# A change to a kernel

A Trainium2 kernel in raw Bass. Each change is traced through the code before it is run; then its result is given, and at the end why.

## The inputs

From the reference program:

~~~python
D_MODEL = 1024
BATCH = 1
SEQ = 512
DEPTH = 1
DEC_BATCH = 8
DEC_SEQ = 8
PAST_LEN = 4096
PAGE_SIZE = 128
D_MIX = D_MODEL
D_A = D_MIX // 2
D_B = D_MIX - D_A
GROUP_DIM = 64
N_GROUPS_A = D_A // GROUP_DIM
N_GROUPS_B = D_B // GROUP_DIM
CONV_A = 3
CONV_B = 31
IN_COLS = 3 * D_A + 2 * D_B
N_EXPERT_GROUPS = 4
EXPERTS_PER_GROUP = 8
N_EXPERTS = N_EXPERT_GROUPS * EXPERTS_PER_GROUP
TOP_K_FINE = 2
D_EXPERT = D_MODEL // 4
RMS_EPS = 1e-6
LN_EPS = 1e-5
kernel_name = "hymba_conv_hier_moe_step"
_drawn_inputs = setup_inputs
def setup_inputs(seed: int = 0) -> dict:
    key = jax.random.key(seed)
    ks = jax.random.split(key, 24)
    f32 = jnp.float32
    nrm = lambda k, shape, s: jax.random.normal(k, shape, f32) * s
    return {
        "x_prompt": nrm(ks[0], (BATCH, SEQ, D_MODEL), 1.0),
        "x_sample": nrm(ks[1], (DEC_BATCH, DEC_SEQ, D_MODEL), 1.0),
        "state_conv_a": nrm(ks[2], (DEPTH, DEC_BATCH, CONV_A - 1, D_A), 1.0),
        "state_conv_b": nrm(ks[3], (DEPTH, DEC_BATCH, CONV_B - 1, D_B), 1.0),
        "g_mix": 1.0 + nrm(ks[4], (DEPTH, D_MODEL), 0.02),
        "w_in": nrm(ks[5], (DEPTH, D_MODEL, IN_COLS), D_MODEL ** -0.5),
        "conv_a_w": nrm(ks[6], (DEPTH, CONV_A, D_A), CONV_A ** -0.5),
        "conv_b_w": nrm(ks[7], (DEPTH, CONV_B, D_B), CONV_B ** -0.5),
        "conv_b_bias": nrm(ks[8], (DEPTH, D_B), 0.02),
        "ln_g": 1.0 + nrm(ks[9], (DEPTH, D_B), 0.02),
        "ln_b": nrm(ks[10], (DEPTH, D_B), 0.02),
        "w_out": nrm(ks[11], (DEPTH, D_MIX, D_MODEL), D_MIX ** -0.5),
        "g_ffn": 1.0 + nrm(ks[12], (DEPTH, D_MODEL), 0.02),
        "w_coarse": nrm(ks[13], (DEPTH, D_MODEL, N_EXPERT_GROUPS), D_MODEL ** -0.5),
        "b_coarse": nrm(ks[14], (DEPTH, N_EXPERT_GROUPS), 0.01),
        "w_fine": nrm(ks[15], (DEPTH, N_EXPERT_GROUPS, D_MODEL, EXPERTS_PER_GROUP), D_MODEL ** -0.5),
        "b_fine": nrm(ks[16], (DEPTH, N_EXPERT_GROUPS, EXPERTS_PER_GROUP), 0.01),
        "w_gate": nrm(ks[17], (DEPTH, N_EXPERTS, D_MODEL, D_EXPERT), D_MODEL ** -0.5),
        "w_up": nrm(ks[18], (DEPTH, N_EXPERTS, D_MODEL, D_EXPERT), D_MODEL ** -0.5),
        "w_down": nrm(ks[19], (DEPTH, N_EXPERTS, D_EXPERT, D_MODEL), D_EXPERT ** -0.5),
        "g_final": 1.0 + nrm(ks[20], (D_MODEL,), 0.02),
    }
def setup_inputs(seed=0):
    import zlib
    import numpy as np
    out = dict(_drawn_inputs(seed))
    spreads = {}
    factors = {'conv_b_bias': 3.144,
     'ln_g': 8.981,
     'ln_b': 3.759,
     'b_coarse': 11.549,
     'b_fine': 13.663,
     'g_final': 25.722,
     'g_ffn': 3.09}
    for name, (base, spread) in spreads.items():
        noise = np.random.default_rng([zlib.crc32(name.encode()), seed]).standard_normal(out[name].shape)
        drawn = base * np.exp(spread * noise) if base else spread * noise
        out[name] = __import__('jax').numpy.asarray(drawn.astype(out[name].dtype))
    for name, factor in factors.items():
        out[name] = (out[name] * factor).astype(out[name].dtype)
    return out
~~~

## The kernel

This version passes the check below. Parts that the changes do not touch are left out, as marked.

~~~python
import concourse.bass as bass
from concourse import mybir
from contextlib import ExitStack
D = 1024
P = 128
KC = D // P
SEQ = 512
NS, SL = 8, 8
NTOK = SEQ + NS * SL
NT = (NTOK + P - 1) // P
TROWS = [min(P, NTOK - t * P) for t in range(NT)]
HALF = NTOK // 2
DA = 512
CC = DA // P
KA, KB = 3, 31
HA, HB = KA - 1, KB - 1
UA = HA + SEQ + NS * (HA + SL)
UB = HB + SEQ + NS * (HB + SL)
SA, SB = HA + SEQ, HB + SEQ
WA, WB = HA + SL, HB + SL
NG, EG = 4, 8
NE = NG * EG
F = 256
T = 64
NSLOT = 6
NPAIR = NE // 2
NBLK = NPAIR + NE + (2 * NTOK - NE * (T // 2 + 1)) // T
NIDX = NBLK + 4
PAD = 2048
QR = NS * HB // 2
XN_DVE = 4
RMS_EPS, LN_EPS = 1e-6, 1e-5
def build_step(nc, a, out):
    fp32, bf16 = mybir.dt.float32, mybir.dt.bfloat16
    i32, u32 = mybir.dt.int32, mybir.dt.uint32
    ALU = mybir.AluOpType
    ACT = mybir.ActivationFunctionType
    AX = mybir.AxisListType
    y_prompt, y_sample, na_p, nb_p, na_s, nb_s = out
    ctx = ExitStack()
    with ctx:
        def sb(name, shape, dt=fp32):
            return ctx.enter_context(nc.sbuf_tensor(name, shape, dt))
        def sem(name):
            return ctx.enter_context(nc.semaphore(name))
        h2_dram = nc.dram_tensor("h2_rows", (NTOK, D), fp32, kind="Internal").ap()
        y_dram = nc.dram_tensor("y_rows", (2 * NTOK, D), fp32, kind="Internal").ap()
        y_half = y_dram.rearrange("r (h d) -> (r h) d", h=2)
        PART = KC * F
        RX = sb("region_x", [P, NT * D])
        RH = sb("region_h", [P, NT * D])
        RW = sb("region_w", [P, 5 * KC * DA])
# ... lines 53 to 59 left out
        SEC = KC * DA
        sec = {n: RW[:, i * SEC:(i + 1) * SEC].rearrange("p (k n) -> p k n", k=KC)
               for i, n in enumerate(["vb", "gb", "c", "va", "b"])}
        w_out_sb = RW[:, 0:2 * SEC].rearrange("p (k n) -> p k n", k=KC)
        places = [(SLOT0, 0, SLOT0, 2 * PART),
                  (RW, 2 * SEC, RW, 2 * SEC + 2 * PART), (RW, 2 * SEC + 3 * PART, RW, 2 * SEC + 5 * PART),
                  (RW, 0, RW, 2 * PART), (z_t, 0, RW, 3 * PART),
                  (RX, D, ub_t, D)]
        slot_gu = [reg[:, lo:lo + 2 * PART] for reg, lo, _, _ in places]
        slot_dn = [reg[:, lo:lo + PART] for _, _, reg, lo in places]
        ub = ub_t[:, :].rearrange("p (c n) -> p c n", c=CC)
        ua = ua_t[:, :].rearrange("p (c n) -> p c n", c=CC)
# ... lines 72 to 91 left out
        yg = [[(SLOT0 if k == 0 else RW)[:, t * D:(t + 1) * D] for t in range(NT)] for k in range(2)]
        ident = sb("ident", [P, P])
        lnmean = sb("lnmean", [P, P])
        before = sb("before", [P, P], bf16)
        onesb = sb("onesb", [P, P], bf16)
        pst = sb("pst", [P, DA])
        prow = pst[0:KB + KA + 3, :]
        grow = sb("grow", [KC, P])
        par = sb("par", [P, CC * (KB + KA + 3)])
        gmix = sb("gmix", [P, KC])
        sa_rows = sb("sa_rows", [NS * HA, DA])
        sb_rows = sb("sb_rows", [P, 2 * DA])
        st_b = sb_rows
        xrow = sb_rows[0:T, :]
        st_p = pst
        hist_b = sb("hist_b", [P, CC * NS * HB])[:, :].rearrange("p (c n) -> p c n", c=CC)
        hist_a = sb("hist_a", [P, CC * NS * HA])[:, :].rearrange("p (c n) -> p c n", c=CC)
        wr = sb("wr", [P, KC * (NG + NE)])
        rbias = sb("rbias", [P, NG + NE])
        small = sb("small", [P, 64])
        lg = sb("lg", [P, NT * (NG + NE)])
        RTW = 900
# ... lines 114 to 122 left out
        PAIRS, ODD, LASTP = NE + 1, NE + 2, NE + 3
        eps_rms, eps_ln = small[:, 60:61], small[:, 61:62]
        carry = sb("carry", [P, 4])[:, :]
        NCON = 19 + 2 * CC
        NP = KB + KA + 3
        parv = par[:, :].rearrange("p (c n) -> p c n", c=CC)
        def wB(c, j):
            return parv[:, c, j:j + 1]
        def wA(c, j):
            return parv[:, c, KB + j:KB + j + 1]
        ps = [ctx.enter_context(nc.psum_tensor(f"bank{i}", [P, 512], fp32)) for i in range(8)]
# ... lines 134 to 136 left out
        s_rp = sem("s_rp")
        s_w = {n: sem(f"s_w_{n}") for n in ["vb", "gb", "c", "va", "b"]}
        s_w0 = sem("s_w0")
        s_wout = sem("s_wout")
        s_xr = sem("s_xr")
# ... lines 142 to 149 left out
        s_xT = sem("s_xT")
        s_hT = sem("s_hT")
        s_rstd1 = sem("s_rstd1")
        s_gT = sem("s_gT")
        s_pT = sem("s_pT")
        s_pe_par = sem("s_pe_par")
        s_chunk = sem("s_chunk")
# ... lines 157 to 170 left out
        s_zb = sem("s_zb")
        s_hist = sem("s_hist")
        s_histc = sem("s_histc")
        s_packb = sem("s_packb")
# ... lines 175 to 216 left out
        s_out = sem("s_out")
        at = [0]
        def col(n):
            at[0] += n
            return rt[:, at[0] - n:at[0]]
        iota32, iotaq, rplace = col(NE), col(NBLK), col(P + T)
        row_hi, row_lo = col(2 * NT), col(2 * NT)
# ... lines 224 to 229 left out
        eid2 = col(2 * NT).rearrange("p (t k) -> p t k", k=2)
        e4, fsel, oh4, pick, dlt = col(NG * NT), col(EG * NT), col(NG), col(NE), col(NT)
        mark = col(2)
        low32, sgn, sgnq, lower = col(2 * NT), col(2 * NT), col(2 * NT), col(2 * NT)
        rankf, rplf = col(2 * NT), col(2 * NT)
        blkf = col(2 * NT)
        assert at[0] <= RTW
        ati = [0]
        def coli(n):
            ati[0] += n
            return rti[:, ati[0] - n:ati[0]]
        ranki, rpl, qrel = coli(2 * NT), coli(2 * NT), coli(2 * NT)
        pari = rtu[:, 0:2 * NT]
        counti, nbi = coli(NE), coli(16 + NE)
        nblki, pairi, parti, rowi = coli(1), coli(1), coli(1), coli(2 * NT)
        PL = P + T
        ohr = ua_t[:, 0:2 * NT * PL].bitcast(bf16).rearrange("p (h i r) -> p h i r", h=2, i=2 * NT)
        ohe = ua_t[:, 2 * NT * PL:2 * NT * PL + 2 * NT * NE].rearrange("p (i e) -> p i e", e=NE)
        ohq = z_t[:, 2 * PART:2 * PART + NT * NBLK].bitcast(bf16).rearrange("p (i q) -> p i q", i=2 * NT)
        vrow, vtok, vge = [z_t[:, 2 * PART + (NT + i) * NBLK:2 * PART + (NT + i + 1) * NBLK] for i in range(3)]
        def two(v, t):
            return v[:, 2 * t:2 * t + 2]
        def ranks(t):
            bank = 6 + min(t, NT - 1) % 2
            return ps[bank][:, 64 + t * NE:64 + (t + 1) * NE]
        def place_rows(engine, t):
            for i in (2 * t, 2 * t + 1):
                for h, part in enumerate((row_hi, row_lo)):
                    ins = engine.tensor_scalar(ohr[:, h, i, :], rplace, rplf[:, i:i + 1], part[:, i:i + 1],
                                               ALU.is_equal, ALU.mult)
            return ins
        lgv = lg[:, :].rearrange("p (t n) -> p t n", t=NT)
        wrv = wr[:, :].rearrange("p (k n) -> p k n", k=KC)
        def sample(ap, start, width, lo, n):
            return ap[:, start:start + NS * width].rearrange("p (s w) -> p s w", s=NS)[:, :, lo:lo + n]
        block = ctx.enter_context(nc.Block())
        @block.sync
        def _(sp):
            xp, xs = a["x_prompt"][0], a["x_sample"].rearrange("s l d -> (s l) d")
            def rows_of(t):
                return xp[t * P:(t + 1) * P, :] if t < NT - 1 else xs[:, :]
            def load_x(t):
                sp.dma_start(x_in[0:TROWS[t], t, :], rows_of(t)).then_inc(s_x[t], 16)
            for t in range(NT):
                load_x(t)
            hb = a["state_conv_b"][0].rearrange("s j c -> (s j) c")
            for i in range(2):
                sp.dma_start(sb_rows[0:QR, i * DA:(i + 1) * DA], hb[i * QR:(i + 1) * QR, :]).then_inc(s_par, 16)
            cols = {"b": 0, "c": 1, "va": 2, "vb": 3, "gb": 4}
            w_in = a["w_in"][0].rearrange("(k p) n -> p k n", p=P)
            for lo, hi, done in ((0, KC // 2, s_w0), (KC // 2, KC, s_w["vb"])):
                sp.dma_start(sec["vb"][:, lo:hi, :], w_in[:, lo:hi, cols["vb"] * DA:(cols["vb"] + 1) * DA]).then_inc(done, 16)
            for n in ("gb", "c", "va", "b"):
                sp.dma_start(sec[n], w_in[:, :, cols[n] * DA:(cols[n] + 1) * DA]).then_inc(s_w[n], 16)
            parts = (a["w_gate"][0].rearrange("e (p k) f -> p e (k f)", k=KC),
                     a["w_up"][0].rearrange("e (p k) f -> p e (k f)", k=KC),
                     a["w_down"][0].rearrange("e (p c) d -> p e (c d)", c=F // P))
            def load_part(i, part, e):
                dst = slot_dn[i] if part == 2 else slot_gu[i][:, part * PART:(part + 1) * PART]
                sp.dma_start(dst, parts[part][:, bass.ds(e, 1), :].rearrange("p e n -> p (e n)"))\
                  .then_inc(s_wexp[i][part], 16)
            def load_expert(i, e):
                for part in range(3):
                    load_part(i, part, e)
            for part in range(2):
                load_part(0, part, 0)
            sp.dma_start(wrv[:, :, 0:NG], a["w_coarse"][0].rearrange("(k p) g -> p k g", p=P)).then_inc(s_rp, 16)
            for g in range(NG):
                sp.dma_start(wrv[:, :, NG + g * EG:NG + (g + 1) * EG],
                             a["w_fine"][0, g].rearrange("(k p) e -> p k e", p=P)).then_inc(s_rp, 16)
            sp.dma_start(rbias[:, 0:NG], a["b_coarse"].to_broadcast([P, NG])).then_inc(s_rp, 16)
            sp.dma_start(rbias[:, NG:NG + NE],
                         a["b_fine"].rearrange("l g e -> l (g e)").to_broadcast([P, NE])).then_inc(s_rp, 16)
            sp.wait_ge(s_chunk, 2 * CC)
            sp.dma_start(w_out_sb, a["w_out"][0].rearrange("(k p) n -> p k n", p=P)).then_inc(s_wout, 16)
            sp.wait_ge(s_chunk, 5 * CC)
            for t in range(NT):
                sp.dma_start(x1[0:TROWS[t], t, :], rows_of(t)).then_inc(s_xr, 16)
            sp.wait_ge(s_cb, 1)
            load_part(0, 2, 0)
            load_expert(1, 1)
            load_expert(2, 2)
            sp.wait_ge(s_za, CC)
            sp.wait_ge(s_zn, CC)
            load_part(5, 1, 5)
            load_part(5, 2, 5)
            sp.wait_ge(s_o, NT)
            load_expert(3, 3)
            sp.wait_ge(s_h2, NT)
            load_part(4, 0, 4)
            load_part(4, 1, 4)
            load_part(4, 2, 4)
            for i in range(2):
                sp.wait_ge(s_h2d[i], 16 * ((NT + 1 - i) // 2))
            sp.wait_ge(s_h2t, NT)
            sp.wait_ge(s_gath[0], 16)
            load_part(5, 0, 5)
            sp.wait_ge(s_tab, 1)
            def reload(it, i):
                last = sp.value_load(bound[0:1, bass.ds(it * NSLOT + (i + 1 - NSLOT), 1)],
                                     min_val=1, max_val=NBLK)
                for part in range(3):
                    if part == 0:
                        sp.wait_ge(s_gu, last)
                    if part == 2:
                        sp.wait_ge(s_down, last)
                    load_part(i, part, it * NSLOT + i)
# ... lines 337 to 348 left out
                      .then_inc(s_yg[k][t], 16)
            for t in range(NT):
                dst = y_prompt[0, t * P:(t + 1) * P, :] if t < NT - 1 else y_sample.rearrange("s l d -> (s l) d")
                sp.wait_ge(s_norm[t], 1)
                sp.dma_start(dst, x1[0:TROWS[t], t, :]).then_inc(s_out, 16)
            sp.wait_ge(s_hout, 16 * 5)
            sp.wait_ge(s_out, 16 * NT)
        @block.scalar
        def _(act):
            def rms(at, n, t, squared, done):
                act.wait_ge(squared, t + 1)
                nc.scalar.activation(small[0:n, at + 24 + t:at + 25 + t], small[0:n, at + t:at + t + 1], ACT.Sqrt,
                                     scale=1.0 / D, bias=eps_rms[0:n, :]).then_inc(done, 1)
            act.dma_start(grow[:, :], a["g_mix"][0].rearrange("(k p) -> k p", p=P)).then_inc(s_gmix, 16)
            r = 0
            for name, n in (("conv_b_w", KB), ("conv_a_w", KA)):
                act.dma_start(prow[r:r + n, :], a[name][0]).then_inc(s_par, 16)
                r += n
            for name in ("conv_b_bias", "ln_g", "ln_b"):
                act.dma_start(prow[r:r + 1, :], a[name]).then_inc(s_par, 16)
                r += 1
            act.dma_start(sa_rows[:, :], a["state_conv_a"][0].rearrange("s j c -> (s j) c")).then_inc(s_par, 16)
            act.wait_ge(s_eps, 1)
            nc.scalar.activation(small[:, 62:63], eps_rms, ACT.Sqrt)
            act.wait_ge(s_const, NCON)
            for t in range(NT):
                act.wait_ge(s_x[t], 16)
                if t:
                    act.wait_ge(s_sq1, t)
                n = TROWS[t]
                nc.scalar.activation(sqj[0:n, :], x_in[0:n, t, :], ACT.Square,
                                     accum_out=small[0:n, t:t + 1]).then_inc(s_sq1, 1)
                rms(0, n, t, s_sq1, s_rms1)
            for t in range(XN_DVE, NT):
                n = TROWS[t]
                act.wait_ge(s_rstd1, t - XN_DVE + 1)
                act.wait_ge(s_xT, t - 1)
                nc.scalar.activation(xn[0:n, t % 2, :], x_in[0:n, t, :], ACT.Copy, scale=small[0:n, 24 + t:25 + t])\
                  .then_inc(s_xn, 1)
            def evac(i, bank, dst, func):
                act.wait_ge(s_chunk, i + 1)
                for j in range(2):
                    ins = nc.scalar.activation(dst[:, j * HALF:(j + 1) * HALF], ps[2 * bank + j][:, 0:HALF], func)
                ins.then_inc(s_evac, 1)
            act.wait_ge(s_pT, 1)
            nc.scalar.activation(par[:, :], ps[1][:, 0:CC * NP], ACT.Copy)
            for c in range(CC):
                nc.scalar.activation(sample(ua[:, c, :], SA, WA, 0, HA),
                                     ps[1][:, 256 + c * NS * HA:256 + (c + 1) * NS * HA].rearrange("p (s j) -> p s j", s=NS),
                                     ACT.Copy)
                ins = nc.scalar.activation(sample(ub[:, c, :], SB, WB, 0, HB),
                                           ps[2 + c // 2][:, (c % 2) * NS * HB:(c % 2 + 1) * NS * HB]
                                           .rearrange("p (s j) -> p s j", s=NS), ACT.Copy)
            ins.then_inc(s_hist, 1)
            act.wait_ge(s_xn, NT)
            for c in range(CC):
                if c:
                    act.wait_ge(s_ub, c)
                evac(2 * c, 0, st[0], ACT.Copy)
                if c == 0:
                    nc.scalar.activation(small[:, 63:64], eps_rms, ACT.Sigmoid)
                evac(2 * c + 1, 1, st[1], ACT.Sigmoid)
            for c in range(CC):
                if c:
                    act.wait_ge(s_ua, c)
                evac(2 * CC + 3 * c, 0, st[2], ACT.Copy)
                if c == 3:
                    act.wait_ge(s_var, 1)
                    for j in range(2):
                        ins = nc.scalar.activation(rs[:, j * HALF:(j + 1) * HALF], ps[6 + j][:, 0:HALF], ACT.Sqrt, bias=eps_ln)
                    ins.then_inc(s_lnsd, 1)
                evac(2 * CC + 3 * c + 1, 1, st[3], ACT.Copy)
                if c == 1:
                    act.wait_ge(s_hist, 3)
                    nc.scalar.activation(st_p[0:HB, :], ps[6][0:HB, :], ACT.Copy)
                    nc.scalar.activation(st_b[0:QR, 0:DA], ps[7][0:QR, :], ACT.Copy).then_inc(s_histc, 1)
                if c == 3:
                    for k in range(CC):
                        act.wait_ge(s_zn, k + 1)
                        nc.scalar.activation(z[:, CC + k, :], z[:, CC + k, :], ACT.Silu,
                                             scale=parv[:, k, KB + KA + 1:KB + KA + 2],
                                             bias=parv[:, k, KB + KA + 2:KB + KA + 3]).then_inc(s_zb, 1)
                if c:
                    act.wait_ge(s_za, c)
                evac(2 * CC + 3 * c + 2, 2, st[4], ACT.Copy)
                if c == 1:
                    act.wait_ge(s_hist, 4)
                    nc.scalar.activation(st_b[0:QR, DA:2 * DA], ps[6][0:QR, :], ACT.Copy).then_inc(s_histc, 1)
                if c == 2:
                    for k in range(CC):
                        act.wait_ge(s_dev, k + 1)
                        nc.scalar.activation(sq[:, k, :], z[:, CC + k, :], ACT.Square).then_inc(s_sqb, 1)
            act.wait_ge(s_var, 1)
            act.dma_start(gffn, a["g_ffn"].to_broadcast([P, D])).then_inc(s_gf, 16)
            for t in range(NT):
# ... lines 444 to 456 left out
                for j in range(2):
                    ins = nc.scalar.activation(h2T[:, 4 * j:4 * j + 4, 0:n],
                                               ps[4 + j][:, 0:4 * n].rearrange("p (k n) -> p k n", k=4), ACT.Copy)
                ins.then_inc(s_h2T, 1)
            act.wait_ge(s_histc, 4)
            act.dma_start(gfin, a["g_final"].rearrange("(l d) -> l d", l=1).to_broadcast([P, D])).then_inc(s_gfin, 16)
            act.dma_start(nb_p[0, 0], st_p[0:HB, :]).then_inc(s_hout, 16)
            act.dma_start(na_s[0].rearrange("s j c -> (s j) c"), st_p[32:32 + NS * HA, :]).then_inc(s_hout, 16)
            act.dma_start(na_p[0, 0], st_p[64:64 + HA, :]).then_inc(s_hout, 16)
            nbs = nb_s[0].rearrange("s j c -> (s j) c")
            for i in range(2):
                act.dma_start(nbs[i * QR:(i + 1) * QR, :], st_b[0:QR, i * DA:(i + 1) * DA]).then_inc(s_hout, 16)
            act.wait_ge(s_mask, NT)
            nc.scalar.activation(e4, e4, ACT.Exp).then_inc(s_ex, 1)
# ... lines 471 to 474 left out
            def tokens_out(n):
                act.wait_ge(s_xt_ps, n)
                nc.scalar.activation(xT[:, :, :].rearrange("p k n -> p (k n)"), ps[0][:, :], ACT.Copy).then_inc(s_xt, 1)
            def block_of(q, b):
                act.wait_ge(s_gu, q * 2 + (b + 1))
                nc.scalar.activation(sg_m, ps[1][:, 0:P], ACT.Silu).then_inc(s_silu, 1)
                tokens_out(q * 2 + (b + 2))
                act.wait_ge(s_down, q * 2 + (b + 1))
                if not isinstance(q, int):
                    act.wait_ge(s_ysc[b], q * 16)
                nc.scalar.activation(yblk[b], ps[3][:, :], ACT.Copy).then_inc(s_yc, 1)
            tokens_out(1)
            for b in range(2):
# ... lines 488 to 494 left out
            for t in range(NT):
# ... lines 496 to 500 left out
                if t < NT - 1:
                    act.wait_ge(s_rstd3, t + 1)
                    nc.scalar.activation(x1[0:n, t, :], x1[0:n, t, :], ACT.Copy,
                                         scale=small[0:n, 40 + t:41 + t]).then_inc(s_scaled, 1)
        @block.gpsimd
        def _(pool):
            pool.memset(eps_rms, RMS_EPS).then_inc(s_eps, 1)
            pool.memset(ident[:, :], 0.0).then_inc(s_const0, 1)
            pool.memset(before[:, :], 1.0).then_inc(s_const0, 1)
            pool.memset(lnmean[:, :], 1.0 / DA).then_inc(s_const, 1)
            pool.memset(onesb[:, :], 1.0).then_inc(s_const, 1)
            for c in range(CC):
                pool.memset(ub[:, c, 0:HB], 0.0).then_inc(s_const, 1)
                pool.memset(ua[:, c, 0:HA], 0.0).then_inc(s_const, 1)
            pool.memset(lg[:, :], 0.0).then_inc(s_const, 1)
            pool.memset(m8, -3.0e38).then_inc(s_const, 1)
# ... lines 517 to 530 left out
            pool.wait_ge(s_const0, 2)
            pool.affine_select(out=ident[:, :], in_=ident[:, :], compare_op=ALU.not_equal, fill=1.0,
                               base=0, pattern=[[-1, P]], channel_multiplier=1).then_inc(s_const, 1)
            pool.affine_select(out=before[:, :], in_=before[:, :], compare_op=ALU.is_gt, fill=0.0,
                               base=0, pattern=[[1, P]], channel_multiplier=-1).then_inc(s_const, 1)
            pool.wait_ge(s_hist, 1)
            for c in range(CC):
                pool.wait_ge(s_evac, 2 * c + 2)
# ... lines 539 to 545 left out
                pool.tensor_copy(hist_b[:, c, :].rearrange("p (s j) -> p s j", s=NS),
                                 sample(ub[:, c, :], SB, WB, SL, HB)).then_inc(s_packb, 1)
            n3 = UA - HA
            for c in range(CC):
                pool.wait_ge(s_evac, 2 * CC + 3 * c + 2)
                pool.tensor_tensor(ua[:, c, HA:HA + SEQ], st[2][:, 0:SEQ], st[3][:, 0:SEQ], ALU.mult)
                pool.tensor_tensor(sample(ua[:, c, :], SA, WA, HA, SL),
                                   st[2][:, SEQ:NTOK].rearrange("p (s l) -> p s l", s=NS),
                                   st[3][:, SEQ:NTOK].rearrange("p (s l) -> p s l", s=NS), ALU.mult).then_inc(s_ua, 1)
                pool.wait_ge(s_ua, c + 1)
                pool.tensor_copy(hist_a[:, c, :].rearrange("p (s j) -> p s j", s=NS),
                                 sample(ua[:, c, :], SA, WA, SL, HA)).then_inc(s_packa, 1)
                base = 5 * c
                if c:
# ... lines 560 to 583 left out
            def fetch(b):
                pool.indirect_dma_start(stage[b], None, h2_dram[:, :],
                                        bass.IndirectOffsetOnAxis(ap=gcol[:, b:b + 1], axis=0),
                                        bounds_check=NTOK - 1, oob_is_err=False).then_inc(s_gath[b], 16)
# ... lines 588 to 593 left out
            def gather(g, b):
                pool.tensor_copy(gcol[:, b:b + 1], gidx[:, bass.ds(g, 1)]).then_inc(s_gi, 1)
                pool.wait_ge(s_gi, g + 1)
                pool.tensor_tensor(carry[:, 0:1], carry[:, 1:2], carry[:, 1:2], ALU.add)
                fetch(b)
            def scatter(g, b):
                pool.wait_ge(s_yc, g + 2)
                pool.tensor_copy(scol[:, b:b + 1], sidx[:, bass.ds(g, 1)]).then_inc(s_si, 1)
                pool.wait_ge(s_si, g + 1)
                pool.tensor_tensor(carry[:, 2:3], carry[:, 1:2], carry[:, 1:2], ALU.add)
                pool.indirect_dma_start(y_half, bass.IndirectOffsetOnAxis(ap=scol[:, b:b + 1], axis=0),
                                        yblk[b], None,
                                        bounds_check=4 * NTOK - 1, oob_is_err=False).then_inc(s_ysc[b], 16)
# ... lines 607 to 614 left out
            with pool.If(odd > 0):
                scatter(pairs * 2, 0)
            for t in range(NT - 1):
                pool.wait_ge(s_scaled, t + 1)
                pool.tensor_tensor(x1[:, t, :], x1[:, t, :], gfin, ALU.mult).then_inc(s_norm[t], 1)
        @block.vector
        def _(dve):
            done = [0]
            def link(ins):
                done[0] += 1
                ins.then_inc(s_dve, 1)
                dve.wait_ge(s_dve, done[0])
            dve.wait_ge(s_const, NCON)
            nc.vector.tensor_scalar(ranki, rowi, 0xFF0, None, ALU.bitwise_and)
            nc.vector.tensor_scalar(rpl, rowi, 0xF, None, ALU.bitwise_and)
            link(nc.vector.tensor_scalar(nblki, parti, 5, 1, ALU.arith_shift_right, ALU.bitwise_and))
            nc.vector.tensor_copy(row_hi, ranki)
            nc.vector.tensor_copy(row_lo, rpl)
            link(nc.vector.tensor_copy(halfp, nblki))
            def rstd(at, n, t):
                c = small[0:n, at + 24 + t:at + 25 + t]
                link(nc.vector.reciprocal(c, c))
            def gain_in(t):
                n = TROWS[t]
                dve.wait_ge(s_xT, t + 1)
                for j in range(2):
                    ins = nc.vector.tensor_tensor(hT[:, 4 * j:4 * j + 4, t * P:t * P + n],
                                                  ps[4 + 2 * (t % 2) + j][:, 0:4 * n].rearrange("p (k n) -> p k n", k=4),
                                                  gmix[:, 4 * j:4 * j + 4].unsqueeze(2).to_broadcast([P, 4, n]), ALU.mult)
                ins.then_inc(s_hT, 1)
            def norm_in(t):
                n = TROWS[t]
                dve.wait_ge(s_rms1, t + 1)
                if t >= XN_DVE:
                    c = small[0:n, 24 + t:25 + t]
                    nc.vector.reciprocal(c, c).then_inc(s_rstd1, 1)
                    return
                rstd(0, n, t)
                if t >= 2:
                    dve.wait_ge(s_xT, t - 1)
                nc.vector.tensor_scalar(xn[0:n, t % 2, :], x_in[0:n, t, :], small[0:n, 24 + t:25 + t], None,
                                        ALU.mult).then_inc(s_xn, 1)
            norm_in(0)
            dve.wait_ge(s_gT, 1)
            link(nc.vector.tensor_copy(gmix[:, :], ps[0][:, 0:KC]))
            for t in range(1, NT + 1):
                if t < NT:
                    norm_in(t)
                gain_in(t - 1)
            dve.wait_ge(s_hist, 1)
            done_conv = [0]
            def conv(ins):
                done_conv[0] += 1
                ins.then_inc(s_conv, 1)
                return done_conv[0]
            for c in range(CC):
                dve.wait_ge(s_ub, c + 1)
                zc = z[:, CC + c, 0:SEQ]
                zs = z[:, CC + c, SEQ:NTOK]
                bias = parv[:, c, KB + KA:KB + KA + 1]
                acc = (zc, conv_odd)
                even = conv(nc.vector.tensor_scalar(zc, ub[:, c, 0:SEQ], wB(c, 0), bias, ALU.mult, ALU.add))
                windows = bass.AP(ub_t, c * UB + SB, ((CC * UB, P), (WB, NS), (1, SL), (1, KB)))
                taps = parv[:, c, 0:KB].unsqueeze(1).unsqueeze(1).to_broadcast([P, NS, SL, KB])
                prod = conv(nc.vector.tensor_tensor(conv_prod.rearrange("p (s l j) -> p s l j", s=NS, l=SL),
                                                    windows, taps, ALU.mult))
                if c:
                    dve.wait_ge(s_conv, joined)
                odd = conv(nc.vector.tensor_scalar(conv_odd, ub[:, c, 1:1 + SEQ], wB(c, 1), None, ALU.mult))
                last = [even, odd]
                for j in range(2, KB):
                    dve.wait_ge(s_conv, last[j % 2])
                    last[j % 2] = conv(nc.vector.scalar_tensor_tensor(out=acc[j % 2], in0=ub[:, c, j:j + SEQ], scalar=wB(c, j),
                                                                      in1=acc[j % 2], op0=ALU.mult, op1=ALU.add))
                    if j == 2:
                        dve.wait_ge(s_conv, prod)
                        summed = conv(nc.vector.tensor_reduce(zs, conv_prod.rearrange("p (n j) -> p n j", j=KB), AX.X, ALU.add))
                    if j == 4:
                        dve.wait_ge(s_conv, summed)
                        conv(nc.vector.tensor_scalar(zs, zs, bias, None, ALU.add))
                dve.wait_ge(s_conv, last[1])
                dve.wait_ge(s_conv, last[0])
                joined = conv(nc.vector.tensor_tensor(zc, zc, conv_odd, ALU.add))
            dve.wait_ge(s_conv, done_conv[0])
            dve.wait_ge(s_hist, 2)
            def add_chunks(v, ready):
                for k in (0, 2):
                    ready(k + 2)
                    ins = nc.vector.tensor_tensor(sq[:, k, :], v(k), v(k + 1), ALU.add)
                link(ins)
                return nc.vector.tensor_tensor(sq[:, 0, :], sq[:, 0, :], sq[:, 2, :], ALU.add)
            add_chunks(lambda k: z[:, CC + k, :], lambda k: None).then_inc(s_cb, 1)
            dve.wait_ge(s_mu, 1)
            for k in range(CC):
                for j in range(2):
                    zz = z[:, CC + k, j * HALF:(j + 1) * HALF]
                    ins = nc.vector.tensor_tensor(zz, zz, ps[6 + j][:, 0:HALF], ALU.subtract)
                ins.then_inc(s_dev, 1)
            add_chunks(lambda k: sq[:, k, :], lambda k: dve.wait_ge(s_sqb, k)).then_inc(s_sqs, 1)
# ... lines 714 to 720 left out
            def logits(t):
                n = TROWS[t]
                dve.wait_ge(s_lg, t + 1)
                nc.vector.tensor_tensor(lgv[0:n, t, :], ps[6 + t % 2][0:n, 0:NG + NE], rbias[0:n, :], ALU.add).then_inc(s_lgc, 1)
# ... lines 725 to 751 left out
            def rank_sum(t):
                return nc.vector.tensor_tensor(pick2.rearrange("p (k e) -> p k e", k=2), ohe[:, 2 * t:2 * t + 2, :],
                                               ranks(t).unsqueeze(1).to_broadcast([P, 2, NE]), ALU.mult)
            def rank_of(t):
                return nc.vector.tensor_reduce(two(rankf, t), pick2.rearrange("p (k e) -> p k e", k=2), AX.X, ALU.add)
            def split(t):
                nc.vector.tensor_scalar(two(qrel, t), two(ranki, t), T.bit_length() - 1, None, ALU.arith_shift_right)
                return nc.vector.tensor_scalar(two(rpl, t), two(ranki, t), T - 1, None, ALU.bitwise_and)
            def shifted(t):
                return nc.vector.tensor_scalar(two(ranki, t), two(rankf, t), float(T // 2), None, ALU.add)
            def halve(t):
                nc.vector.tensor_tensor(two(sgnq, t), two(qrel, t), two(sgn, t), ALU.mult)
                return nc.vector.scalar_tensor_tensor(out=two(lower, t), in0=two(qrel, t), scalar=0.0, in1=two(low32, t),
                                                      op0=ALU.is_equal, op1=ALU.mult)
            def placed(t):
                return nc.vector.tensor_tensor(two(rplf, t), two(rpl, t), two(lower, t), ALU.subtract)
            def place(t):
                dve.wait_ge(s_rank, t + 1)
                rank_sum(t).then_inc(s_ranked, 1)
                dve.wait_ge(s_ranked, t + 1)
                link(rank_of(t))
                link(shifted(t))
                link(split(t))
                link(halve(t))
                placed(t).then_inc(s_place, 1)
            for t in range(NT):
# ... lines 778 to 781 left out
                for j in range(2):
                    xh = x1[0:n, t, j * 512:(j + 1) * 512]
                    lo = 0 if n > T else j * T
                    ins = nc.vector.tensor_tensor(xh, xh, ps[2 * (t % 2) + j][lo:lo + n, :], ALU.add)
                ins.then_inc(s_x1, 1)
                dve.wait_ge(s_rms2, t + 1)
# ... lines 788 to 793 left out
                if t == 0:
                    dve.wait_ge(s_hist, 5)
                    nc.vector.tensor_copy(st_p[64:64 + HA, :], ps[6][0:HA, :]).then_inc(s_histc, 1)
                    dve.wait_ge(s_hist, 6)
                    nc.vector.tensor_copy(st_p[32:32 + NS * HA, :], ps[7][0:NS * HA, :]).then_inc(s_histc, 1)
                else:
                    logits(t - 1)
# ... lines 801 to 860 left out
            def move(q, b):
                dve.wait_ge(s_gath[b], q * 16 + 16)
                if not isinstance(q, int) or b:
                    dve.wait_ge(s_xt_ps, q * 2 + b)
                nc.vector.tensor_copy(xrow.rearrange("r (k p) -> r k p", k=KC),
                                      stage[b].rearrange("r (p k) -> r k p", k=KC)).then_inc(s_mv, 1)
            def block_of(q, b):
                dve.wait_ge(s_silu, q * 2 + (b + 1))
                nc.vector.tensor_tensor(hid, sg_m, ps[1][:, P:2 * P], ALU.mult).then_inc(s_hid, 1)
                dve.wait_ge(s_hT_ps, q * 2 + (b + 1))
                nc.vector.tensor_copy(hidT, ps[2][:, 0:P]).then_inc(s_hidT, 1)
                move(q + 1, b)
            dve.wait_ge(s_hout, 16 * 5)
            move(0, 0)
            move(0, 1)
            with nc.vector.Fori(0, pairs) as q:
                for b in range(2):
                    block_of(q, b)
            with nc.vector.If(odd > 0):
                block_of(pairs, 0)
            dve.wait_ge(s_gfin, 16)
            def rstd_out(t):
                c = small[0:TROWS[t], 40 + t:41 + t]
                dve.wait_ge(s_rms3, t + 1)
                nc.vector.reciprocal(c, c).then_inc(s_rstd3, 1)
            for t in range(NT):
                n = TROWS[t]
                xt = x1[0:n, t, :]
                for k in range(2):
                    dve.wait_ge(s_yg[k][t], 16)
                    ins = nc.vector.scalar_tensor_tensor(out=xt, in0=yg[k][t][0:n, :],
                                                         scalar=w12[0:n, k * NT + t:k * NT + t + 1],
                                                         in1=xt, op0=ALU.mult, op1=ALU.add)
                    if k == 0:
                        ins.then_inc(s_fin1, 1)
                        if t:
                            rstd_out(t - 1)
                        dve.wait_ge(s_fin1, t + 1)
                ins.then_inc(s_fin, 1)
            rstd_out(NT - 1)
            dve.wait_ge(s_rstd3, NT)
            nc.vector.scalar_tensor_tensor(out=xt, in0=xt, scalar=small[0:n, 40 + t:41 + t], in1=gfin[0:n, :],
                                           op0=ALU.mult, op1=ALU.mult).then_inc(s_norm[t], 1)
        @block.tensor
        def _(pe):
            mm = nc.tensor.matmul
            tr = nc.tensor.transpose
            pe.wait_ge(s_const, NCON)
            def keep_busy(n):
                for _ in range(n):
                    mm(ps[5][:, :], onesb[:, :], ident[:, :].bitcast(bf16)[:, 0:2 * P].unsqueeze(1)
                       .to_broadcast([P, 2, 2 * P]), start=True, stop=True)
            keep_busy(8)
            pe.wait_ge(s_gmix, 16)
            tr(ps[0][:, 0:KC], grow[:, :], ident[0:KC, 0:KC]).then_inc(s_gT, 1)
            def params():
                pe.wait_ge(s_par, 16 * 8)
                for c in range(CC):
                    cs = slice(c * P, (c + 1) * P)
                    tr(ps[1][:, c * NP:(c + 1) * NP], prow[:, cs], ident[0:NP, 0:NP])
                    tr(ps[1][:, 256 + c * NS * HA:256 + (c + 1) * NS * HA], sa_rows[:, cs], ident[0:NS * HA, 0:NS * HA])
                    for i in range(2):
                        at = (c % 2) * NS * HB + i * QR
                        ins = tr(ps[2 + c // 2][:, at:at + QR], sb_rows[0:QR, i * DA + c * P:i * DA + (c + 1) * P], ident[0:QR, 0:QR])
                ins.then_inc(s_pT, 1)
            def x_transpose(t):
                n = TROWS[t]
                pe.wait_ge(s_xn, t + 1)
                if t >= 2:
                    pe.wait_ge(s_hT, t - 1)
                for k in range(KC):
                    ins = tr(ps[4 + 2 * (t % 2) + k // 4][:, (k % 4) * n:(k % 4 + 1) * n], xn[0:n, t % 2, k * P:(k + 1) * P],
                             ident[0:n, 0:n])
                ins.then_inc(s_xT, 1)
            def half_chunk(name, c, bank, j, ks):
                for k in ks:
                    ins = mm(ps[2 * bank + j][:, 0:HALF], sec[name][:, k, c * P:(c + 1) * P],
                             hT[:, k, j * HALF:(j + 1) * HALF], start=(k == 0), stop=(k == KC - 1))
                return ins
            def chunk(name, c, bank):
                for k in range(KC):
                    for j in range(2):
                        ins = mm(ps[2 * bank + j][:, 0:HALF], sec[name][:, k, c * P:(c + 1) * P],
                                 hT[:, k, j * HALF:(j + 1) * HALF], start=(k == 0), stop=(k == KC - 1))
                ins.then_inc(s_chunk, 1)
            for t in range(3):
                x_transpose(t)
            params()
            pe.wait_ge(s_w0, 16)
            pe.wait_ge(s_hT, 3)
            half_chunk("vb", 0, 0, 0, range(KC // 2))
            pe.wait_ge(s_w["vb"], 16)
            half_chunk("vb", 0, 0, 0, range(KC // 2, KC))
            for t in range(3, NT):
                x_transpose(t)
            pe.wait_ge(s_hist, 1)
            pe.wait_ge(s_hT, NT)
            half_chunk("vb", 0, 0, 1, range(KC)).then_inc(s_chunk, 1)
            pe.wait_ge(s_w["gb"], 16)
            chunk("gb", 0, 1)
            for c in range(1, CC):
                for i, name in enumerate(("vb", "gb")):
                    pe.wait_ge(s_evac, 2 * c + i - 1)
                    chunk(name, c, i)
            def rows_out(bank, n, src):
                for c in range(CC):
                    ins = tr(ps[bank][0:n, c * P:(c + 1) * P], src(c), ident[:, :])
                ins.then_inc(s_hist, 1)
            for c in range(CC):
                for i, name in enumerate(("c", "va", "b")):
                    if c == 0:
                        pe.wait_ge(s_w[name], 16)
                        if i < 2:
                            pe.wait_ge(s_evac, 2 * CC - 1 + i)
                        else:
                            pe.wait_ge(s_hist, 1)
                    else:
                        pe.wait_ge(s_evac, 2 * CC + 3 * (c - 1) + i + 1)
                    chunk(name, c, i)
                    if (c, i) == (1, 0):
                        pe.wait_ge(s_packb, CC)
                        rows_out(6, HB, lambda c: ub[:, c, SEQ:SEQ + HB])
                        rows_out(7, QR, lambda c: hist_b[:, c, 0:QR])
                    if (c, i) == (1, 2):
                        pe.wait_ge(s_histc, 1)
                        rows_out(6, QR, lambda c: hist_b[:, c, QR:2 * QR])
                    if (c, i) == (2, 2):
                        pe.wait_ge(s_histc, 2)
                        pe.wait_ge(s_cb, 1)
                        for j in range(2):
                            ins = mm(ps[6 + j][:, 0:HALF], lnmean[:, :], sq[:, 0, j * HALF:(j + 1) * HALF],
                                     start=True, stop=True)
                        ins.then_inc(s_mu, 1)
                    if (c, i) == (3, 0):
                        pe.wait_ge(s_sqs, 1)
                        for j in range(2):
                            ins = mm(ps[6 + j][:, 0:HALF], lnmean[:, :], sq[:, 0, j * HALF:(j + 1) * HALF],
                                     start=True, stop=True)
                        ins.then_inc(s_var, 1)
            def output(t, j):
                n = TROWS[t]
                order = list(range(CC - 1)) + list(range(CC, KC)) + [CC - 1]
                for k in order:
                    if (t, j) == (0, 0):
                        if k == 0:
# ... lines 1006 to 1013 left out
            def h2_transpose(t):
                n = TROWS[t]
                pe.wait_ge(s_h2, t + 1)
                if t == 0:
                    pe.wait_ge(s_evac, 5 * CC)
                else:
                    pe.wait_ge(s_h2T, t)
                for k in range(KC):
                    ins = tr(ps[4 + k // 4][:, (k % 4) * n:(k % 4 + 1) * n], h2[0:n, t % 2, k * P:(k + 1) * P], ident[0:n, 0:n])
                ins.then_inc(s_h2t, 1)
            def logits(t):
                n = TROWS[t]
                pe.wait_ge(s_h2T, t + 1)
                if t >= 2:
                    pe.wait_ge(s_lgc, t - 1)
                    pe.wait_ge(s_ranked, t - 1)
                else:
                    pe.wait_ge(s_histc, 4)
                for k in range(KC):
                    ins = mm(ps[6 + t % 2][0:n, 0:NG + NE], h2T[:, k, 0:n], wrv[:, k, :], start=(k == 0), stop=(k == KC - 1))
                ins.then_inc(s_lg, 1)
            def rank(t):
                pe.wait_ge(s_mask, t + 1)
                for v in ((t, NT) if t == NT - 1 else (t,)):
                    for u in range(t + 1):
                        n = TROWS[u]
                        ins = mm(ranks(v), (before if u == v else onesb)[0:n, :],
                                 maskb[0:n, u * NE:(u + 1) * NE], start=(u == 0), stop=(u == t))
                ins.then_inc(s_rank, 1)
# ... lines 1043 to 1045 left out
            for t in range(NT):
# ... lines 1047 to 1065 left out
                if t == 0:
                    pe.wait_ge(s_packa, CC)
                    rows_out(6, HA, lambda c: ua[:, c, SEQ:SEQ + HA])
                    rows_out(7, NS * HA, lambda c: hist_a[:, c, :])
                else:
                    logits(t - 1)
# ... lines 1072 to 1089 left out
            H = T // 2
            def tokens(k0, k1):
                for k in range(k0, k1):
                    ins = tr(ps[0][:, k * T:(k + 1) * T], xrow[:, k * P:(k + 1) * P], ident[0:T, 0:T])
                return ins
            def block_of(g, halves, turn):
# ... lines 1096 to 1111 left out
                pe.wait_ge(s_hid, g + 1)
                tr(ps[2][:, 0:P], hid, ident[:, :]).then_inc(s_hT_ps, 1)
                tokens(KC // 2, KC).then_inc(s_xt_ps, 1)
                pe.wait_ge(s_hidT, g + 1)
# ... lines 1116 to 1150 left out
_INS = ["x_prompt", "x_sample", "state_conv_a", "state_conv_b", "g_mix", "w_in", "conv_a_w", "conv_b_w",
        "conv_b_bias", "ln_g", "ln_b", "w_out", "g_ffn", "w_coarse", "b_coarse", "w_fine", "b_fine",
        "w_gate", "w_up", "w_down", "g_final"]
_OUTS = [(1, SEQ, D), (NS, SL, D), (1, 1, HA, DA), (1, 1, HB, DA), (1, NS, HA, DA), (1, NS, HB, DA)]
def kernel(**inputs):
# ... lines 1156 to 1161 left out
    for name in _INS:
        v = _np.ascontiguousarray(inputs[name])
        arrays[f"in_{name}"] = v
        args[name] = nc.dram_tensor(f"in_{name}", v.shape, _mybir.dt.from_np(v.dtype), kind="ExternalInput").ap()
    for i, shape in enumerate(_OUTS):
        outs.append(nc.dram_tensor(f"out_{i}", shape, _mybir.dt.float32, kind="ExternalOutput").ap())
# ... lines 1168 to 1171 left out
~~~

## The check

Each version is built for the chip and then run in the instruction-level simulator with its race detector on. The run must end, and the outputs must be finite and agree with the reference within bounds. A version can fail by a data race, a semaphore race, a deadlock, NaN or inf, wrong values, a read of memory that it has not written, or a refusal by the build. The simulator fills memory that was never written with NaN and refuses most reads of bytes that still belong to an earlier tile.

## Change 1, to the kernel above

~~~diff
--- before.py
+++ after.py
@@ -272,13 +272,15 @@
                 sp.dma_start(x_in[0:TROWS[t], t, :], rows_of(t)).then_inc(s_x[t], 16)
             for t in range(NT):
                 load_x(t)
+            cols = {"b": 0, "c": 1, "va": 2, "vb": 3, "gb": 4}
+            w_in = a["w_in"][0].rearrange("(k p) n -> p k n", p=P)
+            def load_vb(lo, hi, done):
+                sp.dma_start(sec["vb"][:, lo:hi, :], w_in[:, lo:hi, cols["vb"] * DA:(cols["vb"] + 1) * DA]).then_inc(done, 16)
+            load_vb(0, KC // 2, s_w0)
             hb = a["state_conv_b"][0].rearrange("s j c -> (s j) c")
             for i in range(2):
                 sp.dma_start(sb_rows[0:QR, i * DA:(i + 1) * DA], hb[i * QR:(i + 1) * QR, :]).then_inc(s_par, 16)
-            cols = {"b": 0, "c": 1, "va": 2, "vb": 3, "gb": 4}
-            w_in = a["w_in"][0].rearrange("(k p) n -> p k n", p=P)
-            for lo, hi, done in ((0, KC // 2, s_w0), (KC // 2, KC, s_w["vb"])):
-                sp.dma_start(sec["vb"][:, lo:hi, :], w_in[:, lo:hi, cols["vb"] * DA:(cols["vb"] + 1) * DA]).then_inc(done, 16)
+            load_vb(KC // 2, KC, s_w["vb"])
             for n in ("gb", "c", "va", "b"):
                 sp.dma_start(sec[n], w_in[:, :, cols[n] * DA:(cols[n] + 1) * DA]).then_inc(s_w[n], 16)
             parts = (a["w_gate"][0].rearrange("e (p k) f -> p e (k f)", k=KC),
@@ -391,10 +393,10 @@
                     ins = nc.scalar.activation(dst[:, j * HALF:(j + 1) * HALF], ps[2 * bank + j][:, 0:HALF], func)
                 ins.then_inc(s_evac, 1)
             act.wait_ge(s_pT, 1)
-            nc.scalar.activation(par[:, :], ps[1][:, 0:CC * NP], ACT.Copy)
+            nc.scalar.activation(par[:, :], ps[6][:, 0:CC * NP], ACT.Copy)
             for c in range(CC):
                 nc.scalar.activation(sample(ua[:, c, :], SA, WA, 0, HA),
-                                     ps[1][:, 256 + c * NS * HA:256 + (c + 1) * NS * HA].rearrange("p (s j) -> p s j", s=NS),
+                                     ps[6][:, 256 + c * NS * HA:256 + (c + 1) * NS * HA].rearrange("p (s j) -> p s j", s=NS),
                                      ACT.Copy)
                 ins = nc.scalar.activation(sample(ub[:, c, :], SB, WB, 0, HB),
                                            ps[2 + c // 2][:, (c % 2) * NS * HB:(c % 2 + 1) * NS * HB]
@@ -657,10 +659,15 @@
             norm_in(0)
             dve.wait_ge(s_gT, 1)
             link(nc.vector.tensor_copy(gmix[:, :], ps[0][:, 0:KC]))
-            for t in range(1, NT + 1):
-                if t < NT:
-                    norm_in(t)
-                gain_in(t - 1)
+            norm_in(1)
+            gain_in(0)
+            norm_in(2)
+            gain_in(1)
+            gain_in(2)
+            norm_in(3)
+            norm_in(4)
+            gain_in(3)
+            gain_in(4)
             dve.wait_ge(s_hist, 1)
             done_conv = [0]
             def conv(ins):
@@ -916,12 +923,14 @@
             def params():
                 pe.wait_ge(s_par, 16 * 8)
                 for c in range(CC):
-                    cs = slice(c * P, (c + 1) * P)
-                    tr(ps[1][:, c * NP:(c + 1) * NP], prow[:, cs], ident[0:NP, 0:NP])
-                    tr(ps[1][:, 256 + c * NS * HA:256 + (c + 1) * NS * HA], sa_rows[:, cs], ident[0:NS * HA, 0:NS * HA])
                     for i in range(2):
                         at = (c % 2) * NS * HB + i * QR
-                        ins = tr(ps[2 + c // 2][:, at:at + QR], sb_rows[0:QR, i * DA + c * P:i * DA + (c + 1) * P], ident[0:QR, 0:QR])
+                        tr(ps[2 + c // 2][:, at:at + QR], sb_rows[0:QR, i * DA + c * P:i * DA + (c + 1) * P], ident[0:QR, 0:QR])
+                pe.wait_ge(s_hT, NT - 1)
+                for c in range(CC):
+                    cs = slice(c * P, (c + 1) * P)
+                    tr(ps[6][:, c * NP:(c + 1) * NP], prow[:, cs], ident[0:NP, 0:NP])
+                    ins = tr(ps[6][:, 256 + c * NS * HA:256 + (c + 1) * NS * HA], sa_rows[:, cs], ident[0:NS * HA, 0:NS * HA])
                 ins.then_inc(s_pT, 1)
             def x_transpose(t):
                 n = TROWS[t]
@@ -945,7 +954,6 @@
                 ins.then_inc(s_chunk, 1)
             for t in range(3):
                 x_transpose(t)
-            params()
             pe.wait_ge(s_w0, 16)
             pe.wait_ge(s_hT, 3)
             half_chunk("vb", 0, 0, 0, range(KC // 2))
@@ -953,10 +961,11 @@
             half_chunk("vb", 0, 0, 0, range(KC // 2, KC))
             for t in range(3, NT):
                 x_transpose(t)
-            pe.wait_ge(s_hist, 1)
+            params()
             pe.wait_ge(s_hT, NT)
             half_chunk("vb", 0, 0, 1, range(KC)).then_inc(s_chunk, 1)
             pe.wait_ge(s_w["gb"], 16)
+            pe.wait_ge(s_hist, 1)
             chunk("gb", 0, 1)
             for c in range(1, CC):
                 for i, name in enumerate(("vb", "gb")):
~~~

### Trace

1. Hunks in order.
 - SP: the `sec["vb"]` load becomes `load_vb`. Its first half (`s_w0`) is issued before the two `sb_rows` loads (`s_par`), its second half (`s_w["vb"]`) after them.
 - ACT: `par` and the `ua` history are read from `ps[6]` instead of `ps[1]`. The `ub` history still comes from `ps[2]`/`ps[3]`.
 - DVE: `norm_in`/`gain_in` are unrolled and `gain_in(2)` now precedes `norm_in(3)`. Touches `xn`, `hT`, banks 4 to 7, `s_xn`, `s_hT`, `s_rstd1`.
 - PE `params`: the `sb_rows` transposes come first, then `wait_ge(s_hT, NT - 1)`, then `prow` and `sa_rows` into `ps[6]`.
 - PE main: `params()` moves after `x_transpose(4)`. `wait_ge(s_hist, 1)` moves from before the vb j=1 half to before `chunk("gb", 0, 1)`.

2. SP loads. `cols` and `w_in` are defined before `load_vb` uses them. `load_vb(0, 4, s_w0)` and `load_vb(4, 8, s_w["vb"])` cover k = 0..3 and 4..7, each with its own semaphore and a full 16. Can the new issue order break `s_par`? It counts 2 from SP (`sb_rows`) plus, from ACT, 2 convolution weights, 3 rows and `sa_rows`: 8 DMAs, 128 in all. `pe.wait_ge(s_par, 16 * 8)` waits for the total, so no partial count can meet it. DMA completion order does not matter here, and PE still waits for `s_w0` before k = 0..3 and for `s_w["vb"]` before k = 4..7.

3. Sizes in bank 6. NP = 31+3+3 = 37 and CC*NP = 148 columns. The `sa_rows` part is 256 to 256+4*16 = 320, below 512 fp32, so it fits one bank. Both ACT reads use the same ranges as the PE writes: `par` 0..147, state 256+16c. The writer and the reader both name `ps[6]`, and columns 148..255 are not read. Can a later transpose's start flag damage an earlier one? The Trainium skill's PSUM page says `first_mm` clears bits and not data, and nothing here accumulates, so the data stays.

4. Who else has bank 6? `x_transpose(t)` writes `ps[4 + 2 * (t % 2) + k // 4]`: t = 0, 2, 4 use banks 4/5 and t = 1, 3 use 6/7. The last user before `params` is t = 3, read by `gain_in(3)`. That call's second instruction brings `s_hT` to 4, and its first read bank 6 earlier in the same FIFO engine. `pe.wait_ge(s_hT, NT - 1)` waits for 4, so the bank is drained. `gain_in(4)` may run at the same time, but reads 4/5 only.

5. ACT's reads of bank 6 start after `s_pT`, put on the last `sa_rows` transpose (c = 3). The `sb_rows` transposes into 2/3 are earlier on PE, and matmuls complete in program order, so that one increment covers them. The next PE writer of bank 6 in program order is `rows_out(6, ...)` at (c, i) = (1, 0), far after `wait_ge(s_hist, 1)`. Chunks use 2*bank+j, that is 0 to 5. No bank conflict there.

6. Is bank 1 free for the vb j=1 half, now issued without `s_hist`? Its former content was the parameters, which have moved, and no printed early reader of `ps[1]` remains. It writes `ps[1]` while ACT may read 2, 3 and 6: different banks. ACT's `evac(0, 0, ...)` reads 0 and 1 after `s_chunk` 1, set by that half's last matmul. Bank 0: the g_mix transpose was read by the `gmix` copy, linked before `gain_in(0)`, and the first half waits `s_hT` 3. Closed.

7. Banks 2/3: `params` fills them, ACT copies them, and the last copy carries `s_hist`. `chunk("gb", 0, 1)` writes `ps[2]`/`ps[3]` after `pe.wait_ge(s_hist, 1)`. The moved wait sits exactly ahead of the overwrite. The `pe.wait_ge(s_w["gb"], 16)` before it is independent.

8. DVE order, by hand: norm0, gmix, norm1, gain0, norm2, gain1, gain2, norm3, norm4, gain3, gain4.
 - norm2 waits `s_xT` 1, reusing `xn` slot 0 after transpose 0.
 - gain1 waits `s_xT` 2; gain2 waits `s_xT` 3. `x_transpose(2)` needs `s_xn` 3 (norm2) and `s_hT` 1 (gain0), both earlier.
 - norm3 waits `s_xT` 2, freeing slot 1, already true.
 - norm4 waits `s_rms1` 5, given by ACT from `x_in` alone, with no PE dependence.
 - gain3 waits `s_xT` 4: `x_transpose(3)` needs `s_xn` 4 and `s_hT` 2, both earlier.
 - gain4 waits `s_xT` 5: `x_transpose(4)` needs `s_xn` 5 and `s_hT` 3.
 Every `gain_in` still runs once and `s_hT` ends at 5.

9. Does PE block before what DVE needs? PE: transposes 0..2, `s_w0`, `s_hT` 3 (gain2, whose `s_xT` 3 is already issued), the halves, transposes 3 and 4, then `params`. The wait for `s_hT` 4 needs transpose 3 only, already issued. ACT's t = 4 `xn` write waits `s_rstd1` 1 (norm4) and `s_xT` 3, and stands before `act.wait_ge(s_pT, 1)`. So ACT does not wait for `params` before giving `s_xn` 5, which transpose 4 needs. There is no cycle: `s_pT`, then ACT's copies, then `s_hist`, then gb, DVE conv and GpSimd. `wait_ge(s_hT, NT)` needs transpose 4 only.

10. `s_xn` has two incrementers, DVE (4) and ACT (1). Can ACT's increment meet `wait_ge(s_xn, 4)` in place of norm3's? ACT waits for `s_rstd1` 1, incremented by norm4's reciprocal, which follows norm3's `tensor_scalar` on DVE. The skill's PSUM page describes the VectorE queue as strict FIFO, and its VectorE page says the next op does not start until the pipe empties, though that is no visibility fence. The semaphore order is norm3 then norm4, and removing `gain_in(2)` from between them takes away no wait on `s_xn` or on norm3. The two touch different columns, 27 and 28 of `small`. That closes it.

11. Reads of `hT`. The j=0 half reads tokens 0..287 after `s_hT` 3 (0..383 written), while gain3 writes from 384. The j=1 half reads 288..575 after `s_hT` 5. Disjoint or ordered.

12. Later lifetimes. `prow`, `sa_rows` and `sb_rows` are now read later. Their overwriters on ACT (`st_p`, `st_b`) wait `s_hist` 3, past `s_pT`. `par` and the `ua`/`ub` histories are written by ACT before `s_hist` 1, and DVE and GpSimd both wait `s_hist` 1 before using them. `s_chunk` 1 may now come before `s_hist`, but its ACT reader stands after ACT's own history copies, and SP waits for 8. `rows_out` increments of `s_hist` come after PE has waited for 1, so that wait is met by ACT's increment alone. Aliases of `xn` and `x_in` are left out; ACT's history writes have only moved later relative to the transposes.

13. Operands: ACT reads fp32 PSUM, and the transposes keep their shapes and identities. Nothing new is illegal and no memory grows.

14. Weighing: no fault found. The riskiest new access is the parameter transposes into `ps[6]`, closed by `pe.wait_ge(s_hT, NT - 1)` against `gain_in(3)`. Next is the gb overwrite of `ps[2]`/`ps[3]`, closed by the moved `pe.wait_ge(s_hist, 1)`. The forecast is that the version passes.

Verdict before the run: it passes the check (chance of passing: 93 in 100).

### Result

The version passed the check.

## Why change 1 passed

A near version failed with a data race:

~~~text
PsumBankConflict: PSUM bank conflict (core 0): Activation READ(bank1) and the earlier PE WRITE(bank1) both use PSUM bank 1, partitions 0-31, and nothing orders them: the earlier instruction is PE instruction #81 and engine Activation is only synchronized with PE instructions through #73.
Prior Instruction I-1873 :  PE Matmult out=[dt.float32@bank1_set:[[512, 128], [1, 288]]] in=[dt.float32@region_h_set+4320:[[5120, 128], [1, 288]], dt.float32@region_w_set+3584:[[20480, 128], [1, 128]]] start_tensor_calc=False stop_tensor_calc=True tile_size=(128, 128) tile_position=(0, 0)  update:S[s_chunk]++1
[cut]
~~~

From that version to this one:

~~~diff
--- before.py
+++ after.py
@@ -394,8 +394,8 @@
                 ins.then_inc(s_evac, 1)
             act.wait_ge(s_pT, 1)
-            nc.scalar.activation(par[:, :], ps[1][:, HALF:HALF + CC * NP], ACT.Copy)
+            nc.scalar.activation(par[:, :], ps[6][:, 0:CC * NP], ACT.Copy)
             for c in range(CC):
                 nc.scalar.activation(sample(ua[:, c, :], SA, WA, 0, HA),
-                                     ps[1][:, HALF + CC * NP + c * NS * HA:HALF + CC * NP + (c + 1) * NS * HA].rearrange("p (s j) -> p s j", s=NS),
+                                     ps[6][:, 256 + c * NS * HA:256 + (c + 1) * NS * HA].rearrange("p (s j) -> p s j", s=NS),
                                      ACT.Copy)
                 ins = nc.scalar.activation(sample(ub[:, c, :], SB, WB, 0, HB),
@@ -924,10 +924,12 @@
                 pe.wait_ge(s_par, 16 * 8)
                 for c in range(CC):
-                    cs = slice(c * P, (c + 1) * P)
-                    tr(ps[1][:, HALF + c * NP:HALF + (c + 1) * NP], prow[:, cs], ident[0:NP, 0:NP])
-                    tr(ps[1][:, HALF + CC * NP + c * NS * HA:HALF + CC * NP + (c + 1) * NS * HA], sa_rows[:, cs], ident[0:NS * HA, 0:NS * HA])
                     for i in range(2):
                         at = (c % 2) * NS * HB + i * QR
-                        ins = tr(ps[2 + c // 2][:, at:at + QR], sb_rows[0:QR, i * DA + c * P:i * DA + (c + 1) * P], ident[0:QR, 0:QR])
+                        tr(ps[2 + c // 2][:, at:at + QR], sb_rows[0:QR, i * DA + c * P:i * DA + (c + 1) * P], ident[0:QR, 0:QR])
+                pe.wait_ge(s_hT, NT - 1)
+                for c in range(CC):
+                    cs = slice(c * P, (c + 1) * P)
+                    tr(ps[6][:, c * NP:(c + 1) * NP], prow[:, cs], ident[0:NP, 0:NP])
+                    ins = tr(ps[6][:, 256 + c * NS * HA:256 + (c + 1) * NS * HA], sa_rows[:, cs], ident[0:NS * HA, 0:NS * HA])
                 ins.then_inc(s_pT, 1)
             def x_transpose(t):
~~~

The riskiest edit is moving `pe.wait_ge(s_hist, 1)` below `half_chunk("vb", 0, 0, 1, range(KC))`. Those eight matmuls write `ps[1]` while ACT may still be making its parameter and history copies. They are safe because ACT now reads `par` and the `ua` history from `ps[6]` and the `ub` history from banks 2 and 3, so no copy touches bank 1.

The near version kept the parameters in `ps[1]`, at columns 288 to 499. The matmul writes columns 0 to 287, so no bytes overlapped, yet the checker reported `PsumBankConflict`. Its prior instruction writes `bank1`, 288 columns, and updates `s_chunk`, which makes it the last matmul of that half. ACT was synchronized only through PE #73, likely the transpose that carries `s_pT`, and #81 is eight later, matching the eight matmuls. The deciding rule is in the message and in the Trainium skill's PSUM page: order accesses by bank and quadrant, not by address.

Bank 6 was last used by `x_transpose(3)`. `pe.wait_ge(s_hT, NT - 1)` waits for 4, reached when `gain_in(3)` has read it. The next printed PE writer of bank 6 is `rows_out(6, ...)`, after PE has waited for `s_hist`. Banks 2 and 3 are overwritten by `chunk("gb", 0, 1)` only after that moved wait.

The trace in hindsight. The forecast was right. Step 6 decided it, with steps 3 to 5 clearing bank 6 and step 7 clearing banks 2 and 3. 

Step 10 is the weakest: it leans on the next Vector op not starting until the pipe empties, but the same skill page adds that an op that is not held starts earlier. The pass clears the `s_xn` count in the checker only; on the chip it is not run. Step 12 left the aliases of `xn` and `x_in` open because their lines are left out; the simulator met no race there.

To carry over. When a wait is moved below matmuls, list every PSUM bank that the engine behind that wait may still be reading. Between two engines, disjoint columns in one bank and quadrant do not help, and a bank borrowed instead needs the new write ordered after its last use by another engine, as the wait for `s_hT` does here.
